# A change to a kernel

A Trainium2 kernel in Tile. Each change is traced through the code before it is run; then its result is given, and at the end why.

## The inputs

From the reference program:

~~~python
D_MODEL = 2048
BATCH = 1
SEQ = 256
DEPTH = 1
HEAD_DIM = 128
N_HEADS = D_MODEL // HEAD_DIM
N_HEADS_SB = N_HEADS // 2
N_HEADS_DIL = N_HEADS - N_HEADS_SB
D_SB = N_HEADS_SB * HEAD_DIM
D_DIL = N_HEADS_DIL * HEAD_DIM
QKV_WIDTH = 3 * (D_SB + D_DIL)
DILATED_BRANCHES = ((128, 1), (512, 4), (2048, 16))
QUERY_BLOCK = 128
D_FF = 5504
CONV_WIDTH = 3
ROPE_THETA = 10000.0
RMS_EPS = 1e-6
kernel_name = 'hybrid_stickbreaking_dilated_convffn_layer'
_drawn_inputs = setup_inputs
def setup_inputs(seed: int = 0) -> dict:
    key = jax.random.key(seed)
    ks = jax.random.split(key, 16)
    f32 = jnp.float32
    def gain(k, n):
        return 1.0 + 0.05 * jax.random.normal(k, (DEPTH, n), f32)
    return {
        'x': jax.random.normal(ks[0], (BATCH, SEQ, D_MODEL), f32),
        'pre_mix_gain': gain(ks[1], D_MODEL),
        'post_mix_gain': gain(ks[2], D_MODEL),
        'pre_ffn_gain': gain(ks[3], D_MODEL),
        'post_ffn_gain': gain(ks[4], D_MODEL),
        'w_in': jax.random.normal(ks[5], (DEPTH, D_MODEL, QKV_WIDTH), f32) * D_MODEL ** -0.5,
        'sb_out_gain': gain(ks[6], D_SB),
        'dil_out_gain': gain(ks[7], D_DIL),
        'w_out': jax.random.normal(ks[8], (DEPTH, D_SB + D_DIL, D_MODEL), f32) * (D_SB + D_DIL) ** -0.5,
        'w_up': jax.random.normal(ks[9], (DEPTH, D_MODEL, 2 * D_FF), f32) * D_MODEL ** -0.5,
        'conv_w': jax.random.normal(ks[10], (DEPTH, CONV_WIDTH, 2 * D_FF), f32) * CONV_WIDTH ** -0.5,
        'conv_b': 0.02 * jax.random.normal(ks[11], (DEPTH, 2 * D_FF), f32),
        'w_down': jax.random.normal(ks[12], (DEPTH, D_FF, D_MODEL), f32) * D_FF ** -0.5,
    }
def setup_inputs(seed=0):
    import zlib
    import numpy as np
    out = dict(_drawn_inputs(seed))
    spreads = {}
    factors = {'conv_b': 3.435}
    for name, (base, spread) in spreads.items():
        noise = np.random.default_rng([zlib.crc32(name.encode()), seed]).standard_normal(out[name].shape)
        drawn = base * np.exp(spread * noise) if base else spread * noise
        out[name] = __import__('jax').numpy.asarray(drawn.astype(out[name].dtype))
    for name, factor in factors.items():
        out[name] = (out[name] * factor).astype(out[name].dtype)
    return out
~~~

## The kernel

This version passes the check below. Parts that the changes do not touch are left out, as marked.

~~~python
from contextlib import ExitStack
import numpy as np
import concourse.bass as bass
import concourse.tile as tile
from concourse import mybir
from concourse._compat import with_exitstack
F32 = mybir.dt.float32
F32R = mybir.dt.float32r
BF16 = mybir.dt.bfloat16
AF = mybir.ActivationFunctionType
ALU = mybir.AluOpType
PSUM = bass.MemoryType.PSUM
P = 128
D = 2048
S = 256
KT = D // P
NH = 16
DFF = 5504
FT = DFF // P
EPS = 1e-6
RAW_BUFS = 5
SCALE = 128.0 ** -0.5
NEG = -1e30
C_TRI, C_LNC, C_COS, C_SIN, C_MSK, C_ID, C_END = 0, 128, 512, 768, 1024, 1152, 1280
P_PRE, P_HEAD, P_FFN, P_CW, P_CB, P_END = 0, 16, 32, 48, 48 + 258, 48 + 258 + 86
NPAIR = 10
PAIRS = [(4 * m, 4 * m + 1) for m in range(NPAIR)]
SINGLES = [k for k in range(FT) if not any(k in pr for pr in PAIRS)]
def _down_plan(cp):
    left = list(SINGLES)
    plan = [("one", left.pop(0)) for _ in range(0 if cp else 2)]
    for m in range(NPAIR):
        plan.append(("pair", m))
        plan += [("one", left.pop(0)) for _ in range(2 if cp or m < NPAIR - 1 else 0)]
    return plan + [("one", k) for k in left]
@with_exitstack
def layer_kernel(ctx: ExitStack, tc: tile.TileContext, a, out: bass.AP):
    nc = tc.nc
    V, A, T, G = nc.vector, nc.scalar, nc.tensor, nc.gpsimd
    cpool = ctx.enter_context(tc.tile_pool(name="cpool", bufs=1))
    wpool = ctx.enter_context(tc.tile_pool(name="wpool", bufs=3))
    small = ctx.enter_context(tc.tile_pool(name="small", bufs=4))
    ps_mm = ctx.enter_context(tc.tile_pool(name="ps_mm", bufs=4, space=PSUM))
    ps_at = ctx.enter_context(tc.tile_pool(name="ps_at", bufs=4, space=PSUM))
    pinned = [False]
    def pin(ins):
        if pinned[0]:
            tc.keep_in_program_order(ins)
        return ins
    HALF = 1024
    def load(src, w, piece=HALF):
        raws = []
        for lo in range(0, w, piece):
            n = min(piece, w - lo)
            raw = wpool.tile([P, n], F32, tag="raw", name="raw", bufs=RAW_BUFS, padded_shape=[P, HALF])
            nc.sync.dma_start(raw, src[:, lo:lo + n])
            raws.append(raw)
        return raws
    def split(raws):
        return [low(raw, high(raw)) for raw in raws]
    def high(raw):
        wh = wpool.tile([P, raw.shape[1]], F32R, tag="wh", name="wh", bufs=4, padded_shape=[P, HALF])
        pin(A.copy(wh, raw))
        return wh
    def low(raw, wh):
        wl = wpool.tile([P, raw.shape[1]], F32R, tag="wl", name="wl", bufs=4, padded_shape=[P, HALF])
        pin(V.tensor_tensor(wl, raw, wh.bitcast(F32), op=ALU.subtract))
        return wh, wl
    def mm_stationary(ps, parts, hi, lo):
        for i, (wh, wl) in enumerate(parts):
            for j in range(8):
                k = 8 * i + j
                ws = wh[:, j * P:(j + 1) * P]
                T.matmul(ps, ws, hi[:, k, :], start=(k == 0), stop=False)
                T.matmul(ps, ws, lo[:, k, :], start=False, stop=False)
            for j in range(8):
                k = 8 * i + j
                T.matmul(ps, wl[:, j * P:(j + 1) * P], hi[:, k, :], start=False, stop=(k == KT - 1))
    def mm_stationary_late(pair, hi, lo):
        for ps, parts in pair:
            for k in range(KT):
                for w in parts[k // 8]:
                    T.matmul(ps, w[:, k % 8 * P:(k % 8 + 1) * P], hi[:, k, :], start=(k == 0 and w is parts[0][0]), stop=False)
        for ps, parts in pair:
            for k in range(KT):
                T.matmul(ps, parts[k // 8][0][:, k % 8 * P:(k % 8 + 1) * P], lo[:, k, :], start=False, stop=(k == KT - 1))
    def mm_moving(ps, parts, hi, lo, k0, first, last, ts=(0, 1)):
        k1 = k0
        for i, (wh, wl) in enumerate(parts):
            n = wh.shape[1] // 512
            for t in ts:
                tc_ = slice(t * P, (t + 1) * P)
                for j in range(n):
                    k = k1 + j
                    ws = wh[:, j * 512:(j + 1) * 512]
                    T.matmul(ps[t], hi[:, k, tc_], ws, start=(first and i == 0 and j == 0), stop=False)
                    T.matmul(ps[t], lo[:, k, tc_], ws, start=False, stop=False)
                for j in range(n):
                    k = k1 + j
                    T.matmul(ps[t], hi[:, k, tc_], wl[:, j * 512:(j + 1) * 512], start=False,
                             stop=(last and i == len(parts) - 1 and j == n - 1))
            k1 += n
    def rstd_of(v, n):
        l = small.tile([P, n], F32, tag=f"rl{n}", name="rl")
        A.activation(l, v, AF.Ln)
        r0 = small.tile([P, n], F32, tag=f"r0{n}", name="r0")
        A.activation(r0, l, AF.Exp, scale=-0.5)
        q = small.tile([P, n], F32, tag=f"rq{n}", name="rq")
        V.tensor_tensor(q, r0, r0, op=ALU.mult)
        V.tensor_tensor(q, q, v, op=ALU.mult)
        V.tensor_scalar(q, q, -0.5, 1.5, op0=ALU.mult, op1=ALU.add)
        r = small.tile([P, n], F32, tag=f"rr{n}", name="rr")
        V.tensor_tensor(r, r0, q, op=ALU.mult)
        return r
    chunks = []
# ... lines 116 to 128 left out
    raws, parts_of, between = {}, {}, {}
    LOADS, SPLITS = 2, 1
    def ahead(i, splits=SPLITS):
        if i + LOADS >= len(chunks):
            down.load(2 * (i + 1 + LOADS - len(chunks)))
        if i + 1 == len(chunks):
            down.prepare(2)
        while len(raws) < min(len(chunks), i + 1 + LOADS):
            j = len(raws)
            if j in between:
                nc.sync.dma_start(*between[j])
            raws[j] = load(chunks[j][3], chunks[j][4])
        while len(parts_of) < min(len(chunks), i + 1 + splits):
            j = len(parts_of)
            parts_of[j] = split(raws[j])
        return parts_of[i]
    A.preload_act_table_set("natural_log_exp_and_others")
    gpre = cpool.tile([P, KT], F32, name="gpre")
    par = cpool.tile([P, P_END], F32, name="par")
    ident = cpool.tile([P, P], F32, name="ident")
    hT = [cpool.tile([P, KT, S], F32R, tag=f"hT{i}", name=f"hT{i}") for i in range(2)]
    phA = tc.tile_pool(name="phA", bufs=2)
    apool = phA.__enter__()
    cst = apool.tile([P, C_END - P], F32, name="cst", bufs=1)
    x1 = apool.tile([P, 2, D], F32, name="x1", bufs=1)
    x1_kept = nc.dram_tensor("x1_kept", (S, D), F32, kind="Internal").ap()
    mix = [apool.tile([P, NH, S], F32R, name=f"mix{i}", bufs=1) for i in range(2)]
    mg = apool.tile([P, 2, D], F32, name="mg", bufs=1)
    gbc = apool.tile([P, D], F32, name="gbc", bufs=1)
    xt = mg.rearrange("p t d -> p (t d)").rearrange("p (k s) -> p k s", k=KT)
    def load_x(lo, hi):
        nc.sync.dma_start(xt[:, lo:hi, :], a["xT"][:, lo * S:hi * S].rearrange("p (k s) -> p k s", k=hi - lo))
    def split_x(lo, hi):
        for k in range(lo, hi):
            gp = gpre[:, k:k + 1]
            A.activation(hT[0][:, k, :], xt[:, k, :], AF.Copy, scale=gp)
            V.scalar_tensor_tensor(hT[1][:, k, :], xt[:, k, :], gp, hT[0][:, k, :].bitcast(F32), op0=ALU.mult, op1=ALU.subtract)
    raws[0], parts_of[0] = [], []
    for k in range(4):
        raws[0] += load(chunks[0][3][:, k * 512:(k + 1) * 512], 512)
        load_x(k, k + 1)
        if k == 0:
            nc.sync.dma_start(gpre, a["par"][:, P_PRE:P_PRE + KT])
        split_x(k, k + 1)
        parts_of[0] += split(raws[0][k:k + 1])
    for i in range(1, 4):
        load_x(4 * i, 4 * i + 4)
        raws[i] = load(chunks[i][3], chunks[i][4])
        split_x(4 * i, 4 * i + 4)
        if i == 1:
            parts_of[1] = split(raws[1])
    between[4] = (x1[:, 0, :], a["x"][0:P, :])
    between[5] = (x1[:, 1, :], a["x"][P:S, :])
    between[6] = (cst, a["cst"][:, 0:C_ID])
    between[7] = (par, a["par"])
    nc.scalar.dma_start(ident, a["cst"][:, C_ID:C_END])
    negones = cpool.tile([P, P], F32, name="negones")
    G.memset(negones, -1.0)
    ones = cpool.tile([P, P], F32, name="ones")
    G.memset(ones, 1.0)
    tri = cpool.tile([P, P], F32R, name="tri")
    idb = cpool.tile([P, P], BF16, name="idb")
    mskb = cpool.tile([P, P], BF16, name="mskb")
    rB = apool.tile([P, 2, S], F32, name="rB", bufs=1)
    cosR = apool.tile([P, 2, S], F32, name="cosR", bufs=1)
    sinR = apool.tile([P, 2, S], F32, name="sinR", bufs=1)
    rstd1 = cpool.tile([P, 2], F32, name="rstd1")
    def along_rows(r, name):
        ps = ps_at.tile([P, S], F32, tag="at", name=name)
        for t in range(2):
            dg = small.tile([P, P], F32, tag="diag", name="diag", bufs=1)
# ... lines 200 to 202 left out
    def first_norm():
# ... lines 204 to 206 left out
        ss = small.tile([P, 2], F32, tag="ssx", name="ssx", bufs=1)
        for t in range(2):
            A.activation(gbc, x1[:, t, :], AF.Square, accum_out=ss[:, t:t + 1])
        v0 = small.tile([P, 2], F32, tag="vx", name="vx", bufs=1)
# ... lines 211 to 219 left out
    def finish_head(h, at, den):
        vt = vts[h // 4]
        hc = slice((h % 4) * P, (h % 4 + 1) * P)
        po = ps_at.tile([P, 2, P], F32, tag="at", name="po")
        T.matmul(po[:, 0, :], at[:, 0:P], vt[:, 0, hc], start=True, stop=True)
        T.matmul(po[:, 1, :], at[:, P:2 * P], vt[:, 0, hc], start=True, stop=False)
        T.matmul(po[:, 1, :], at[:, 2 * P:3 * P], vt[:, 1, hc], start=False, stop=True)
        hs = small.tile([P, 2], F32, tag="hs", name="hs")
        for t in range(2):
            jk = apool.tile([P, P], F32, tag="jk", name="jk")
            A.activation(jk, po[:, t, :], AF.Square, accum_out=hs[:, t:t + 1])
        v = small.tile([P, 2], F32, tag="hv", name="hv")
        if den is None:
            V.tensor_scalar(v, hs, 1.0 / P, EPS, op0=ALU.mult, op1=ALU.add)
        else:
            e2 = small.tile([P, 2], F32, tag="e2", name="e2")
            V.scalar_tensor_tensor(e2, den, EPS, den, op0=ALU.mult, op1=ALU.mult)
            V.scalar_tensor_tensor(v, hs, 1.0 / P, e2, op0=ALU.mult, op1=ALU.add)
        r = rstd_of(v, 2)
        on = apool.tile([P, 2, P], F32, tag="on", name="on")
        for t in range(2):
            V.tensor_scalar(on[:, t, :], po[:, t, :], r[:, t:t + 1], None, op0=ALU.mult)
        yield
        pt = ps_at.tile([P, S], F32, tag="at", name="pt")
        for t in range(2):
            T.transpose(pt[:, t * P:(t + 1) * P], on[:, t, :], ident)
        gp = par[:, P_HEAD + h:P_HEAD + h + 1]
        A.activation(mix[0][:, h, :], pt, AF.Copy, scale=gp)
        V.scalar_tensor_tensor(mix[1][:, h, :], pt, gp, mix[0][:, h, :].bitcast(F32), op0=ALU.mult, op1=ALU.subtract)
    def stick_head(h, ps):
        qk = apool.tile([P, 2, S], F32, tag="qk", name="qk", bufs=3)
        V.tensor_tensor(qk, ps, rB, op=ALU.mult)
        yield
        z = ps_at.tile([P, 3 * P], F32, tag="at", name="z")
        T.matmul(z[:, 0:S], qk[:, 1, 0:P], qk[:, 0, :], start=True, stop=False, skip_group_check=True)
        T.matmul(z[:, S:3 * P], qk[:, 1, P:S], qk[:, 0, P:S], start=False, stop=False, skip_group_check=True)
        T.matmul(z[:, 0:P], idb, mskb, start=False, stop=False, skip_group_check=True)
        T.matmul(z[:, S:3 * P], idb, mskb, start=False, stop=True, skip_group_check=True)
        e = apool.tile([P, 3 * P], F32, tag="t15", name="e", bufs=3)
        A.activation(e, z, AF.Abs)
        A.activation(e, e, AF.Exp, scale=-1.0)
        A.activation(e, e, AF.Ln, bias=1.0)
        sp = apool.tile([P, 3 * P], F32, tag="t15", name="sp", bufs=3)
        V.scalar_tensor_tensor(sp, z, 0.0, e, op0=ALU.max, op1=ALU.add)
        sph = apool.tile([P, 3 * P], F32R, tag="t2", name="sph", bufs=3, padded_shape=[P, 512])
        A.copy(sph, sp)
        spl = apool.tile([P, 3 * P], F32R, tag="t2", name="spl", bufs=3, padded_shape=[P, 512])
        V.tensor_tensor(spl, sp, sph.bitcast(F32), op=ALU.subtract)
        yield
        T.matmul(z, tri, sph, start=False, stop=False, skip_group_check=True)
        T.matmul(z, tri, spl, start=False, stop=False, skip_group_check=True)
        T.matmul(z[:, P:S], negones, sp[:, S:3 * P], start=False, stop=True, skip_group_check=True)
        at = apool.tile([P, 3 * P], F32, tag="atw", name="atw", bufs=3)
        A.activation(at, z, AF.Exp)
        yield
        yield from finish_head(h, at, None)
    def dilated_head(h, ps):
        rot = apool.tile([P, 2, S], F32, tag="t2", name="rot", bufs=3)
        A.copy(rot[0:64], ps[64:128])
        A.copy(rot[64:128], ps[0:64])
        qk = apool.tile([P, 2, S], F32, tag="qk", name="qk", bufs=3)
        V.tensor_tensor(qk, ps, cosR, op=ALU.mult)
        V.tensor_tensor(rot, rot, sinR, op=ALU.mult)
        V.tensor_tensor(qk, qk, rot, op=ALU.add)
        yield
        z = ps_at.tile([P, 3 * P], F32, tag="at", name="z")
        T.matmul(z[:, 0:P], qk[:, 0, 0:P], qk[:, 1, 0:P], start=True, stop=True)
        T.matmul(z[:, P:3 * P], qk[:, 0, P:S], qk[:, 1, :], start=True, stop=True)
        sm = apool.tile([P, 3 * P], F32, tag="t15", name="sm", bufs=3)
        m = small.tile([P, 2], F32, tag="m", name="m")
        den = small.tile([P, 2], F32, tag="den", name="den")
        for t, cs in ((0, slice(0, P)), (1, slice(P, 3 * P))):
            V.tensor_tensor_reduce(sm[:, cs], z[:, cs], cst[:, C_LNC + cs.start:C_LNC + cs.stop], scale=1.0, scalar=NEG,
                                   op0=ALU.add, op1=ALU.max, accum_out=m[:, t:t + 1])
        V.tensor_scalar(m, m, -1.0, None, op0=ALU.mult)
        for t, cs in ((0, slice(0, P)), (1, slice(P, 3 * P))):
            A.activation(sm[:, cs], sm[:, cs], AF.Exp, bias=m[:, t:t + 1], accum_out=den[:, t:t + 1])
        yield
        pt = ps_at.tile([P, 3 * P], F32, tag="at", name="ptw")
        for i in range(3):
            T.transpose(pt[:, i * P:(i + 1) * P], sm[:, i * P:(i + 1) * P], ident)
        at = apool.tile([P, 3 * P], F32, tag="atw", name="atw", bufs=3)
        A.copy(at, pt)
        yield
        yield from finish_head(h, at, den)
    class Rows:
        def __init__(self, dst, name):
            self.dst = dst
            self.ss = small.tile([P, 2, 4], F32, tag="ss" + name, name="ss" + name, bufs=1)
        def squares(self, ps, t, c):
            jk = wpool.tile([P, 512], BF16, tag="jks", name="jks", bufs=1)
            pin(A.activation(jk, ps, AF.Square, accum_out=self.ss[:, t, c:c + 1]))
        def take(self, ps, t, c):
            cs = slice(c * 512, (c + 1) * 512)
            pin(V.scalar_tensor_tensor(self.dst[:, t, cs], ps, -0.5, gbc[:, cs], op0=ALU.mult, op1=ALU.mult))
        def mean(self, t):
            v = small.tile([P, 1], F32, tag="rv", name="rv")
            jk = small.tile([P, 4], F32, tag="rj", name="rj")
            pin(V.tensor_scalar(jk, self.ss[:, t, :], 1.0 / D, EPS, op0=ALU.mult, op1=ALU.add, accum_out=v))
            r0 = small.tile([P, 1], F32, tag="rr", name="rr")
            pin(A.activation(r0, v, AF.Ln))
            pin(A.activation(r0, r0, AF.Exp, scale=-0.5))
            return v, r0
        def newton(self, v, r0):
            q = small.tile([P, 1], F32, tag="rq", name="rq")
            pin(V.scalar_tensor_tensor(q, r0, v, r0, op0=ALU.mult, op1=ALU.mult))
            r = small.tile([P, 1], F32, tag="rs", name="rs")
            pin(V.scalar_tensor_tensor(r, q, 3.0, r0, op0=ALU.subtract, op1=ALU.mult))
            return r
    def second_norm():
        rs = [sq.newton(*sq.mean(t)) for t in range(2)]
        r2B = cpool.tile([P, S], F32, name="r2B")
        V.tensor_scalar(r2B, along_rows(rs, "r2ps"), -0.5, None, op0=ALU.mult)
        return r2B
    active = []
    def step():
        for gen in list(active):
            if next(gen, "end") == "end":
                active.remove(gen)
    mm = {}
    rows = None
    up_u = {}
    r2B = None
    yt = None
    phB = None
    late = None
    LATE = 2
    gate = [None]
    pair = [None]
    def convolved(ps, p, s):
        f = FT * s + p
        cw = lambda n: par[:, P_CW + 3 * f + n:P_CW + 3 * f + n + 1]
        u = phB.tile([P, S], F32, tag="u", name="u")
        V.tensor_tensor(u, ps, r2B, op=ALU.mult)
        cv = phB.tile([P, S], F32, tag=f"cv{s}", name="cv")
        A.activation(cv, u, AF.Identity, scale=cw(2), bias=par[:, P_CB + f:P_CB + f + 1])
        V.scalar_tensor_tensor(cv[:, 1:], u[:, :S - 1], cw(1), cv[:, 1:], op0=ALU.mult, op1=ALU.add)
        V.scalar_tensor_tensor(cv[:, 2:], u[:, :S - 2], cw(0), cv[:, 2:], op0=ALU.mult, op1=ALU.add)
        if s == 0:
            A.activation(cv, cv, AF.Gelu_apprx_tanh)
            gate[0] = cv
        else:
            m, odd = p // 4, p % 4
            if p in SINGLES:
                n = SINGLES.index(p)
                V.tensor_tensor(cv, gate[0], cv, op=ALU.mult)
                A.copy(yt[0][:, n, :], cv)
                V.tensor_tensor(yt[1][:, n, :], cv, yt[0][:, n, :].bitcast(F32), op=ALU.subtract)
                return
            if odd == 0:
                pair[0] = phB.tile([P, 8, P], F32, tag="pair", name="pair", bufs=1)
            y = pair[0]
            V.tensor_tensor(y[:, 2 * odd:2 * odd + 2, :], gate[0], cv, op=ALU.mult)
            if odd == 1:
                a11, a21, a12, a22, s1, s2, s3, s4 = (y[:, j, :] for j in range(8))
                V.tensor_tensor(s1, a22, a21, op=ALU.subtract)
                V.tensor_tensor(s3, a11, a21, op=ALU.subtract)
                V.scalar_tensor_tensor(s2, s1, -1.0, a11, op0=ALU.mult, op1=ALU.subtract)
                V.tensor_tensor(s4, a12, s2, op=ALU.add)
                for dst, src in ((slice(0, 1), slice(0, 1)), (slice(1, 7), slice(2, 8))):
                    A.copy(yp[0][:, m, dst, :], y[:, src, :])
                    V.tensor_tensor(yp[1][:, m, dst, :], y[:, src, :], yp[0][:, m, dst, :].bitcast(F32), op=ALU.subtract)
    class Down:
        AHEAD = 3
        PAIR = (
# ... lines 385 to 389 left out
        ONE = ((4, 1, 0), (3, 0, 512), (2, 0, 0), (8, 1, 512))
        def __init__(self):
            self.units, self.tiles = [], []
            for cp in range(2):
                at = 0
                for kind, j in _down_plan(cp):
                    first = len(self.tiles)
                    n = 2 if kind == "pair" else 1
                    for _ in range(n):
                        self.tiles.append(a["w_dn"][cp, :, at:at + 1024])
                        at += 1024
                    if kind == "pair":
                        for what, prods in self.PAIR:
                            self.units.append((cp, what, j, first, prods))
                    else:
                        self.units.append((cp, "one", j, first, self.ONE))
            self.raws, self.parts, self.sums = [], [], {}
            self.left = {}
            for u in self.units:
                for bank, _, _ in u[4]:
                    self.left[u[0], bank] = self.left.get((u[0], bank), 0) + 1
            self.begun = set()
        def load(self, n):
            while len(self.raws) < min(len(self.tiles), n):
                raw = wpool.tile([P, HALF], F32, tag="raw", name="raw", bufs=RAW_BUFS, padded_shape=[P, HALF])
                nc.sync.dma_start(raw, self.tiles[len(self.raws)])
                self.raws.append(raw)
        def prepare(self, n):
            while len(self.parts) < min(len(self.units), n):
                cp, what, j, first, _ = self.units[len(self.parts)]
                self.load(first + 5)
                ra = self.raws[first]
                if what == "one":
                    src = ra
                else:
                    rb = self.raws[first + 1]
                    if what == "T13":
                        t13, t24 = spare[:, D:D + HALF], spare[:, D + HALF:]
                        self.sums = {"T13": t13, "T24": t24, "Rb": rb, "Ra": ra[:, 512:]}
                        b12 = ra[:, 0:512].rearrange("p (o c) -> p o c", o=1).broadcast_to([P, 2, 512])
                        two = lambda x: x.rearrange("p (o c) -> p o c", o=2)
                        V.tensor_tensor(two(t13), b12, two(rb), op=ALU.add)
                        V.tensor_tensor(t24[:, 0:512], t13[:, 0:512], rb[:, 512:], op=ALU.add)
                        V.tensor_tensor(t24[:, 512:], t24[:, 0:512], ra[:, 512:], op=ALU.add)
                    src = self.sums[what]
                self.parts.append(low(src, high(src)))
        def multiply(self, u, prods=None):
            cp, what, j, _, every = self.units[u]
            wh, wl = self.parts[u]
            for bank, row, c in every if prods is None else prods:
                if what == "one":
                    n = SINGLES.index(j)
                    hi, lo = (y[:, n, row * P:(row + 1) * P] for y in yt)
                else:
                    hi, lo = (y[:, j, row, :] for y in yp)
                ps = self.ps[bank]
                self.left[cp, bank] -= 1
                cs = slice(c, c + 512)
                T.matmul(ps, hi, wh[:, cs], start=(cp, bank) not in self.begun, stop=False)
                T.matmul(ps, lo, wh[:, cs], start=False, stop=False)
                T.matmul(ps, hi, wl[:, cs], start=False, stop=self.left[cp, bank] == 0)
                self.begun.add((cp, bank))
        def combine(self, cp):
            c0, c1 = slice(1024 * cp, 1024 * cp + 512), slice(1024 * cp + 512, 1024 * cp + 1024)
            p1, p5, p6, p7 = (self.ps[b] for b in (1, 5, 6, 7))
            A.copy(fg[:, 0, c0], p1)
            V.tensor_tensor(fg[:, 1, c0], p6, fg[:, 0, c0], op=ALU.add)
            V.tensor_tensor(fg[:, 0, c1], p5, fg[:, 1, c0], op=ALU.add)
            V.tensor_tensor(fg[:, 1, c0], p7, fg[:, 1, c0], op=ALU.add)
            V.tensor_tensor(fg[:, 1, c1], p5, fg[:, 1, c0], op=ALU.add)
        def close(self, cp, bank):
            t, c, op = {2: (0, 0, ALU.add), 3: (0, 1, ALU.subtract), 4: (1, 0, ALU.add), 8: (1, 1, ALU.subtract)}[bank]
            col = 2 * cp + c
            dst = fg[:, t, col * 512:(col + 1) * 512]
            V.tensor_tensor(dst, self.ps[bank], dst, op=op)
            rows.squares(dst, t, col)
            return lambda: rows.take(dst, t, col)
        def run(self):
            n = len(self.units) // 2
            last_pair = max(u for u in range(n) if self.units[u][1] != "one")
            for cp in range(2):
                self.ps = {b: ps_at.tile([P, 512], F32, tag="at", name=f"p{b}") for b in (5, 7, 6, 1)}
                self.ps |= {b: ps_mm.tile([P, 512], F32, tag="mm", name=f"p{b}") for b in (4, 3, 2, 8)}
                for u in range(cp * n, (cp + 1) * n - (3 if cp else 0)):
                    self.prepare(u + 1 + self.AHEAD)
                    self.multiply(u)
                    if u == cp * n + last_pair:
                        self.combine(cp)
                if cp == 0:
                    for b in (4, 3, 2, 8):
                        self.close(0, b)()
            u = 2 * n - 3
            self.prepare(2 * n)
            def put(t, lo, hi, r):
                V.scalar_tensor_tensor(fg[:, t, lo:hi], fg[:, t, lo:hi], r, x1s[2 * t + lo // HALF][:, lo % HALF:(hi - 1) % HALF + 1], op0=ALU.mult, op1=ALU.add)
                nc.sync.dma_start(out[t * P:(t + 1) * P, lo:hi], fg[:, t, lo:hi])
            x1s = []
            for h in range(4):
                x1s.append(wpool.tile([P, HALF], F32, tag="raw", name="x1b", bufs=RAW_BUFS, padded_shape=[P, HALF]))
                nc.sync.dma_start(x1s[h], x1_kept[h // 2 * P:(h // 2 + 1) * P, h % 2 * HALF:(h % 2 + 1) * HALF])
            for t, banks in ((0, (2, 3)), (1, (4, 8))):
                takes = []
                for b in banks:
                    for v in range(u, 2 * n):
                        self.multiply(v, [x for x in self.ONE if x[0] == b])
                    takes.append(self.close(1, b))
                vr = rows.mean(t)
                for take in takes:
                    take()
                r = rows.newton(*vr)
                cuts = (0, 512, 1024, 1536, 2048) if t == 0 else (0, 256, 1024, 1536, 2048)
                for lo, hi in zip(cuts, cuts[1:]):
                    put(t, lo, hi, r)
    down = Down()
    for i, (kind, p, s, _, w) in enumerate(chunks):
        parts = ahead(i, 0 if (kind, p, s) == ("out", 3, 3) else SPLITS)
        if kind == "v":
            if s == 0:
                mm["v"] = [ps_mm.tile([P, 512], F32, tag="mm", name="mmv") for _ in range(2)]
# ... lines 509 to 511 left out
        if kind in ("v", "qk") and late is not None:
            if late == 0:
# ... lines 514 to 516 left out
                vts[g] = apool.tile([P, 2, 512], F32, tag="vt", name="vt")
# ... lines 518 to 524 left out
        elif kind == "qk":
            if s == 0:
                mm["qk"] = ps_mm.tile([P, 2, S], F32, tag="mm", name="mmqk")
            mm_stationary(mm["qk"][:, s, :], parts, hT[0], hT[1])
            if s == 1:
                active.append(stick_head(p, mm["qk"]) if p < 8 else dilated_head(p, mm["qk"]))
        elif kind == "out":
            if s == 0:
                mm["out", p] = [ps_mm.tile([P, 512], F32, tag="mm", name="mmo") for _ in range(2)]
                if rows is None:
                    nc.sync.dma_start(gbc, a["gpost"][0:1, :].partition_broadcast(P))
                    rows = Rows(mg, "o")
# ... lines 537 to 545 left out
            else:
# ... lines 547 to 549 left out
                sq = Rows(None, "n")
                def square(t, *cs):
                    for c in cs:
                        sq.squares(x1[:, t, col(c)], t, c)
# ... lines 554 to 560 left out
                def turn(t, b):
                    if b not in pts:
                        pts[b] = ps_at.tile([P, 2, S], F32, tag="at", name="pth")
                    for j in range(2):
                        k = 2 * b + j
                        pin(T.transpose(pts[b][:, j, t * P:(t + 1) * P], x1[:, t, k * P:(k + 1) * P], ident))
                def highs(b, eng):
                    for j in range(2):
                        k = 2 * b + j
# ... lines 570 to 637 left out
                phB = ctx.enter_context(tc.tile_pool(name="phB", bufs=2))
                yt = [phB.tile([P, len(SINGLES), S], F32R, name=f"yt{i}", bufs=1) for i in range(2)]
                yp = [phB.tile([P, NPAIR, 7, P], F32R, name=f"yp{i}", bufs=1) for i in range(2)]
        else:
            ps = ps_mm.tile([P, S], F32, tag="mm", name="mmu")
            if p == 0 and s == 0:
                held = [(ps, parts)]
                continue
            if p == 0:
                held.append((ps, parts))
                mm_stationary_late(held, hT[0], hT[1])
                pinned[0] = True
                r2B = second_norm()
                pinned[0] = False
                convolved(held[0][0], 0, 0)
            else:
                mm_stationary(ps, parts, hT[0], hT[1])
            convolved(ps, p, s)
        step()
    spare = cpool.tile([P, 2 * D], F32, tag="hT1", name="spare")
    gbc = spare[:, 0:D]
    nc.sync.dma_start(gbc, a["gpost"][1:2, :].partition_broadcast(P))
    fg = cpool.tile([P, 2, D], F32, tag="hT0", name="fg")
    rows = Rows(fg, "d")
# ... lines 662 to 692 left out
    par = np.concatenate([
        cols(inp["pre_mix_gain"], KT), cols(heads, NH), cols(inp["pre_ffn_gain"], KT),
        np.asarray(inp["conv_w"])[0].reshape(3, 2 * FT, P).transpose(2, 1, 0).reshape(P, 6 * FT),
        cols(inp["conv_b"], 2 * FT)], 1)
    dn = np.asarray(inp["w_down"])[0].reshape(FT, P, 4, 512)
    blocks = []
    for cp in range(2):
# ... lines 700 to 717 left out
def kernel(**inputs):
# ... lines 719 to 722 left out
    aps = {n: nc.dram_tensor(f"in_{n}", v.shape, F32, kind="ExternalInput").ap() for n, v in arrays.items()}
    out = nc.dram_tensor("out_0", (S, D), F32, kind="ExternalOutput").ap()
# ... lines 725 to 729 left out
~~~

## The check

Each version is built for the chip and then run in the instruction-level simulator with its race detector on. The run must end, and the outputs must be finite and agree with the reference within bounds. A version can fail by a data race, a semaphore race, a deadlock, NaN or inf, wrong values, a read of memory that it has not written, or a refusal by the build. The simulator fills memory that was never written with NaN and refuses most reads of bytes that still belong to an earlier tile. Tile gives a tile its slot at its first write; tiles of one tag take their slots in the order in which the code first writes them, while other ready work may be reordered; a deadlock over slots is found when the kernel is built. The race detector takes semaphore waits and drains, with what follows from them, as order. Queue order serves between TensorE's matmuls and transposes, except in the row-tile case below; on another engine it does not order a compute instruction's write after an earlier compute instruction's read, whatever the distance. It also counts as data races, when nothing orders them, two engines on one PSUM bank and 32-partition quadrant, reads included; two matmuls from different row tiles of one tiling mode into one bank and quadrant; and two Pool instructions in which different Q7 cores both read or both write the same 16 partitions, the cores being counted from each operand's start partition. A wait on an engine's compute instruction covers its earlier compute instructions. Most reads of SBUF or PSUM bytes last written under another tensor's name are refused, padding included.

## Change 1, to the kernel above

~~~diff
--- before.py
+++ after.py
@@ -23,15 +23,17 @@
 NEG = -1e30
 C_TRI, C_LNC, C_COS, C_SIN, C_MSK, C_ID, C_END = 0, 128, 512, 768, 1024, 1152, 1280
 P_PRE, P_HEAD, P_FFN, P_CW, P_CB, P_END = 0, 16, 32, 48, 48 + 258, 48 + 258 + 86
-NPAIR = 10
-PAIRS = [(4 * m, 4 * m + 1) for m in range(NPAIR)]
+NPAIR = 11
+HELD = 4
+PAIRS = [(FT // NPAIR * m, FT // NPAIR * m + 1) for m in range(NPAIR)]
 SINGLES = [k for k in range(FT) if not any(k in pr for pr in PAIRS)]
 def _down_plan(cp):
     left = list(SINGLES)
     plan = [("one", left.pop(0)) for _ in range(0 if cp else 2)]
+    spread = len(left) - HELD
     for m in range(NPAIR):
         plan.append(("pair", m))
-        plan += [("one", left.pop(0)) for _ in range(2 if cp or m < NPAIR - 1 else 0)]
+        plan += [("one", left.pop(0)) for _ in range((m + 1) * spread // NPAIR - m * spread // NPAIR)]
     return plan + [("one", k) for k in left]
 @with_exitstack
 def layer_kernel(ctx: ExitStack, tc: tile.TileContext, a, out: bass.AP):
@@ -66,24 +68,28 @@
         wl = wpool.tile([P, raw.shape[1]], F32R, tag="wl", name="wl", bufs=4, padded_shape=[P, HALF])
         pin(V.tensor_tensor(wl, raw, wh.bitcast(F32), op=ALU.subtract))
         return wh, wl
-    def mm_stationary(ps, parts, hi, lo):
+    def mm_stationary(ps, parts, h):
         for i, (wh, wl) in enumerate(parts):
             for j in range(8):
                 k = 8 * i + j
-                ws = wh[:, j * P:(j + 1) * P]
-                T.matmul(ps, ws, hi[:, k, :], start=(k == 0), stop=False)
-                T.matmul(ps, ws, lo[:, k, :], start=False, stop=False)
+                T.matmul(ps, wh[:, j * P:(j + 1) * P], h[:, k, :, :], start=(k == 0), stop=False, skip_group_check=True)
             for j in range(8):
                 k = 8 * i + j
-                T.matmul(ps, wl[:, j * P:(j + 1) * P], hi[:, k, :], start=False, stop=(k == KT - 1))
-    def mm_stationary_late(pair, hi, lo):
+                T.matmul(ps[:, 0, :], wl[:, j * P:(j + 1) * P], h[:, k, 0, :], start=False, stop=(k == KT - 1), skip_group_check=True)
+    def mm_stationary_late(pair, h):
         for ps, parts in pair:
             for k in range(KT):
                 for w in parts[k // 8]:
-                    T.matmul(ps, w[:, k % 8 * P:(k % 8 + 1) * P], hi[:, k, :], start=(k == 0 and w is parts[0][0]), stop=False)
+                    T.matmul(ps[:, 0, :], w[:, k % 8 * P:(k % 8 + 1) * P], h[:, k, 0, :], start=(k == 0 and w is parts[0][0]), stop=False, skip_group_check=True)
         for ps, parts in pair:
             for k in range(KT):
-                T.matmul(ps, parts[k // 8][0][:, k % 8 * P:(k % 8 + 1) * P], lo[:, k, :], start=False, stop=(k == KT - 1))
+                T.matmul(ps[:, 1, :], parts[k // 8][0][:, k % 8 * P:(k % 8 + 1) * P], h[:, k, 1, :], start=False, stop=(k == KT - 1), skip_group_check=True)
+    def both(ps, pool, name):
+        half = pool.tile([P, S], F32, tag="half", name="half", bufs=1)
+        A.copy(half, ps[:, 1, :])
+        u = pool.tile([P, S], F32, tag=name, name=name)
+        V.tensor_tensor(u, ps[:, 0, :], half, op=ALU.add)
+        return u
     def mm_moving(ps, parts, hi, lo, k0, first, last, ts=(0, 1)):
         k1 = k0
         for i, (wh, wl) in enumerate(parts):
@@ -146,7 +152,8 @@
     gpre = cpool.tile([P, KT], F32, name="gpre")
     par = cpool.tile([P, P_END], F32, name="par")
     ident = cpool.tile([P, P], F32, name="ident")
-    hT = [cpool.tile([P, KT, S], F32R, tag=f"hT{i}", name=f"hT{i}") for i in range(2)]
+    hT2 = cpool.tile([P, KT, 2, S], F32R, tag="hT", name="hT")
+    hT = [hT2[:, :, i, :] for i in range(2)]
     phA = tc.tile_pool(name="phA", bufs=2)
     apool = phA.__enter__()
     cst = apool.tile([P, C_END - P], F32, name="cst", bufs=1)
@@ -156,21 +163,31 @@
     mg = apool.tile([P, 2, D], F32, name="mg", bufs=1)
     gbc = apool.tile([P, D], F32, name="gbc", bufs=1)
     xt = mg.rearrange("p t d -> p (t d)").rearrange("p (k s) -> p k s", k=KT)
-    def load_x(lo, hi):
-        nc.sync.dma_start(xt[:, lo:hi, :], a["xT"][:, lo * S:hi * S].rearrange("p (k s) -> p k s", k=hi - lo))
+    def load_x(lo, hi, eng=nc.sync):
+        eng.dma_start(xt[:, lo:hi, :], a["xT"][:, lo * S:hi * S].rearrange("p (k s) -> p k s", k=hi - lo))
     def split_x(lo, hi):
         for k in range(lo, hi):
             gp = gpre[:, k:k + 1]
             A.activation(hT[0][:, k, :], xt[:, k, :], AF.Copy, scale=gp)
             V.scalar_tensor_tensor(hT[1][:, k, :], xt[:, k, :], gp, hT[0][:, k, :].bitcast(F32), op0=ALU.mult, op1=ALU.subtract)
     raws[0], parts_of[0] = [], []
-    for k in range(4):
-        raws[0] += load(chunks[0][3][:, k * 512:(k + 1) * 512], 512)
-        load_x(k, k + 1)
-        if k == 0:
-            nc.sync.dma_start(gpre, a["par"][:, P_PRE:P_PRE + KT])
-        split_x(k, k + 1)
-        parts_of[0] += split(raws[0][k:k + 1])
+    nc.scalar.dma_start(gpre, a["par"][:, P_PRE:P_PRE + KT])
+    warm = cpool.tile([P, 512], BF16, name="warm")
+    V.memset(warm, 0.0)
+    idle = ps_at.tile([P, 512], F32, tag="at", name="idle")
+    for _ in range(8):
+        T.matmul(idle, warm[:, 0:P], warm, start=True, stop=True)
+    for lo, hi in ((0, 1), (1, 2), (2, 4)):
+        raws[0] += load(chunks[0][3][:, lo * 512:hi * 512], (hi - lo) * 512)
+        load_x(lo, hi, nc.scalar)
+        if lo == 0:
+            V.tensor_scalar(hT[0][:, 0, :], xt[:, 0, :], gpre[:, 0:1], None, op0=ALU.mult)
+            parts_of[0] += split(raws[0][-1:])
+            V.scalar_tensor_tensor(hT[1][:, 0, :], xt[:, 0, :], gpre[:, 0:1], hT[0][:, 0, :].bitcast(F32), op0=ALU.mult, op1=ALU.subtract)
+        else:
+            split_x(lo, hi)
+            parts_of[0] += split(raws[0][-1:])
+    nc.scalar.dma_start(ident, a["cst"][:, C_ID:C_END])
     for i in range(1, 4):
         load_x(4 * i, 4 * i + 4)
         raws[i] = load(chunks[i][3], chunks[i][4])
@@ -181,14 +198,13 @@
     between[5] = (x1[:, 1, :], a["x"][P:S, :])
     between[6] = (cst, a["cst"][:, 0:C_ID])
     between[7] = (par, a["par"])
-    nc.scalar.dma_start(ident, a["cst"][:, C_ID:C_END])
-    negones = cpool.tile([P, P], F32, name="negones")
+    negones = apool.tile([P, P], F32, name="negones", bufs=1)
     G.memset(negones, -1.0)
     ones = cpool.tile([P, P], F32, name="ones")
     G.memset(ones, 1.0)
-    tri = cpool.tile([P, P], F32R, name="tri")
-    idb = cpool.tile([P, P], BF16, name="idb")
-    mskb = cpool.tile([P, P], BF16, name="mskb")
+    tri = apool.tile([P, P], F32R, name="tri", bufs=1)
+    idb = apool.tile([P, P], BF16, name="idb", bufs=1)
+    mskb = apool.tile([P, P], BF16, name="mskb", bufs=1)
     rB = apool.tile([P, 2, S], F32, name="rB", bufs=1)
     cosR = apool.tile([P, 2, S], F32, name="cosR", bufs=1)
     sinR = apool.tile([P, 2, S], F32, name="sinR", bufs=1)
@@ -246,9 +262,8 @@
         gp = par[:, P_HEAD + h:P_HEAD + h + 1]
         A.activation(mix[0][:, h, :], pt, AF.Copy, scale=gp)
         V.scalar_tensor_tensor(mix[1][:, h, :], pt, gp, mix[0][:, h, :].bitcast(F32), op0=ALU.mult, op1=ALU.subtract)
-    def stick_head(h, ps):
-        qk = apool.tile([P, 2, S], F32, tag="qk", name="qk", bufs=3)
-        V.tensor_tensor(qk, ps, rB, op=ALU.mult)
+    def stick_head(h, qk):
+        V.tensor_tensor(qk, qk, rB, op=ALU.mult)
         yield
         z = ps_at.tile([P, 3 * P], F32, tag="at", name="z")
         T.matmul(z[:, 0:S], qk[:, 1, 0:P], qk[:, 0, :], start=True, stop=False, skip_group_check=True)
@@ -273,12 +288,11 @@
         A.activation(at, z, AF.Exp)
         yield
         yield from finish_head(h, at, None)
-    def dilated_head(h, ps):
+    def dilated_head(h, qk):
         rot = apool.tile([P, 2, S], F32, tag="t2", name="rot", bufs=3)
-        A.copy(rot[0:64], ps[64:128])
-        A.copy(rot[64:128], ps[0:64])
-        qk = apool.tile([P, 2, S], F32, tag="qk", name="qk", bufs=3)
-        V.tensor_tensor(qk, ps, cosR, op=ALU.mult)
+        A.copy(rot[0:64], qk[64:128])
+        A.copy(rot[64:128], qk[0:64])
+        V.tensor_tensor(qk, qk, cosR, op=ALU.mult)
         V.tensor_tensor(rot, rot, sinR, op=ALU.mult)
         V.tensor_tensor(qk, qk, rot, op=ALU.add)
         yield
@@ -303,19 +317,20 @@
         yield
         yield from finish_head(h, at, den)
     class Rows:
-        def __init__(self, dst, name):
+        def __init__(self, dst, name, blocks=4):
             self.dst = dst
-            self.ss = small.tile([P, 2, 4], F32, tag="ss" + name, name="ss" + name, bufs=1)
+            self.ss = small.tile([P, 2, blocks], F32, tag="ss" + name, name="ss" + name, bufs=1)
         def squares(self, ps, t, c):
             jk = wpool.tile([P, 512], BF16, tag="jks", name="jks", bufs=1)
+            jk = jk[:, 0:ps.shape[-1]]
             pin(A.activation(jk, ps, AF.Square, accum_out=self.ss[:, t, c:c + 1]))
         def take(self, ps, t, c):
             cs = slice(c * 512, (c + 1) * 512)
             pin(V.scalar_tensor_tensor(self.dst[:, t, cs], ps, -0.5, gbc[:, cs], op0=ALU.mult, op1=ALU.mult))
-        def mean(self, t):
+        def mean(self, t, n=4):
             v = small.tile([P, 1], F32, tag="rv", name="rv")
-            jk = small.tile([P, 4], F32, tag="rj", name="rj")
-            pin(V.tensor_scalar(jk, self.ss[:, t, :], 1.0 / D, EPS, op0=ALU.mult, op1=ALU.add, accum_out=v))
+            jk = small.tile([P, n], F32, tag="rj", name="rj", padded_shape=[P, 5])
+            pin(V.tensor_scalar(jk, self.ss[:, t, 0:n], 1.0 / D, EPS, op0=ALU.mult, op1=ALU.add, accum_out=v))
             r0 = small.tile([P, 1], F32, tag="rr", name="rr")
             pin(A.activation(r0, v, AF.Ln))
             pin(A.activation(r0, r0, AF.Exp, scale=-0.5))
@@ -349,8 +364,8 @@
     def convolved(ps, p, s):
         f = FT * s + p
         cw = lambda n: par[:, P_CW + 3 * f + n:P_CW + 3 * f + n + 1]
-        u = phB.tile([P, S], F32, tag="u", name="u")
-        V.tensor_tensor(u, ps, r2B, op=ALU.mult)
+        u = both(ps, phB, "u")
+        V.tensor_tensor(u, u, r2B, op=ALU.mult)
         cv = phB.tile([P, S], F32, tag=f"cv{s}", name="cv")
         A.activation(cv, u, AF.Identity, scale=cw(2), bias=par[:, P_CB + f:P_CB + f + 1])
         V.scalar_tensor_tensor(cv[:, 1:], u[:, :S - 1], cw(1), cv[:, 1:], op0=ALU.mult, op1=ALU.add)
@@ -359,7 +374,7 @@
             A.activation(cv, cv, AF.Gelu_apprx_tanh)
             gate[0] = cv
         else:
-            m, odd = p // 4, p % 4
+            m, odd = p // (FT // NPAIR), p % (FT // NPAIR)
             if p in SINGLES:
                 n = SINGLES.index(p)
                 V.tensor_tensor(cv, gate[0], cv, op=ALU.mult)
@@ -405,9 +420,11 @@
                         self.units.append((cp, "one", j, first, self.ONE))
             self.raws, self.parts, self.sums = [], [], {}
             self.left = {}
-            for u in self.units:
+            for i, u in enumerate(self.units):
                 for bank, _, _ in u[4]:
-                    self.left[u[0], bank] = self.left.get((u[0], bank), 0) + 1
+                    last = bank == 8 and i >= len(self.units) - HELD
+                    for key in ((1, 8, 0), (1, 8, 256)) if last else ((u[0], bank),):
+                        self.left[key] = self.left.get(key, 0) + 1
             self.begun = set()
         def load(self, n):
             while len(self.raws) < min(len(self.tiles), n):
@@ -424,7 +441,7 @@
                 else:
                     rb = self.raws[first + 1]
                     if what == "T13":
-                        t13, t24 = spare[:, D:D + HALF], spare[:, D + HALF:]
+                        t13, t24 = room[:, 3, 0:HALF], room[:, 3, HALF:]
                         self.sums = {"T13": t13, "T24": t24, "Rb": rb, "Ra": ra[:, 512:]}
                         b12 = ra[:, 0:512].rearrange("p (o c) -> p o c", o=1).broadcast_to([P, 2, 512])
                         two = lambda x: x.rearrange("p (o c) -> p o c", o=2)
@@ -433,73 +450,90 @@
                         V.tensor_tensor(t24[:, 512:], t24[:, 0:512], ra[:, 512:], op=ALU.add)
                     src = self.sums[what]
                 self.parts.append(low(src, high(src)))
-        def multiply(self, u, prods=None):
+        def multiply(self, u, prods=None, lo=0, hi=512):
             cp, what, j, _, every = self.units[u]
             wh, wl = self.parts[u]
             for bank, row, c in every if prods is None else prods:
                 if what == "one":
                     n = SINGLES.index(j)
-                    hi, lo = (y[:, n, row * P:(row + 1) * P] for y in yt)
+                    yh, yl = (y[:, n, row * P:(row + 1) * P] for y in yt)
                 else:
-                    hi, lo = (y[:, j, row, :] for y in yp)
-                ps = self.ps[bank]
-                self.left[cp, bank] -= 1
-                cs = slice(c, c + 512)
-                T.matmul(ps, hi, wh[:, cs], start=(cp, bank) not in self.begun, stop=False)
-                T.matmul(ps, lo, wh[:, cs], start=False, stop=False)
-                T.matmul(ps, hi, wl[:, cs], start=False, stop=self.left[cp, bank] == 0)
-                self.begun.add((cp, bank))
+                    yh, yl = (y[:, j, row, :] for y in yp)
+                key = (cp, bank) if hi - lo == 512 else (cp, bank, lo)
+                ps = self.ps[key[1:]]
+                self.left[key] -= 1
+                cs = slice(c + lo, c + hi)
+                T.matmul(ps, yh, wh[:, cs], start=key not in self.begun, stop=False)
+                T.matmul(ps, yl, wh[:, cs], start=False, stop=False)
+                T.matmul(ps, yh, wl[:, cs], start=False, stop=self.left[key] == 0)
+                self.begun.add(key)
         def combine(self, cp):
             c0, c1 = slice(1024 * cp, 1024 * cp + 512), slice(1024 * cp + 512, 1024 * cp + 1024)
-            p1, p5, p6, p7 = (self.ps[b] for b in (1, 5, 6, 7))
+            p1, p5, p6, p7 = (self.ps[b,] for b in (1, 5, 6, 7))
             A.copy(fg[:, 0, c0], p1)
             V.tensor_tensor(fg[:, 1, c0], p6, fg[:, 0, c0], op=ALU.add)
             V.tensor_tensor(fg[:, 0, c1], p5, fg[:, 1, c0], op=ALU.add)
             V.tensor_tensor(fg[:, 1, c0], p7, fg[:, 1, c0], op=ALU.add)
             V.tensor_tensor(fg[:, 1, c1], p5, fg[:, 1, c0], op=ALU.add)
-        def close(self, cp, bank):
+        def close(self, cp, bank, lo=0, hi=512):
             t, c, op = {2: (0, 0, ALU.add), 3: (0, 1, ALU.subtract), 4: (1, 0, ALU.add), 8: (1, 1, ALU.subtract)}[bank]
             col = 2 * cp + c
-            dst = fg[:, t, col * 512:(col + 1) * 512]
-            V.tensor_tensor(dst, self.ps[bank], dst, op=op)
-            rows.squares(dst, t, col)
-            return lambda: rows.take(dst, t, col)
+            dst = fg[:, t, col * 512 + lo:col * 512 + hi]
+            V.tensor_tensor(dst, self.ps[(bank,) if hi - lo == 512 else (bank, lo)], dst, op=op)
+            rows.squares(dst, t, col + (1 if lo else 0))
+            return lambda eng: eng.tensor_tensor(dst, dst, gbc[:, col * 512 + lo:col * 512 + hi], op=ALU.mult)
         def run(self):
             n = len(self.units) // 2
             last_pair = max(u for u in range(n) if self.units[u][1] != "one")
+            later = []
             for cp in range(2):
-                self.ps = {b: ps_at.tile([P, 512], F32, tag="at", name=f"p{b}") for b in (5, 7, 6, 1)}
-                self.ps |= {b: ps_mm.tile([P, 512], F32, tag="mm", name=f"p{b}") for b in (4, 3, 2, 8)}
-                for u in range(cp * n, (cp + 1) * n - (3 if cp else 0)):
+                self.ps = {(b,): ps_at.tile([P, 512], F32, tag="at", name=f"p{b}") for b in (5, 7, 6, 1)}
+                self.ps |= {(b,): ps_mm.tile([P, 512], F32, tag="mm", name=f"p{b}") for b in (4, 3, 2, 8)}
+                for u in range(cp * n, (cp + 1) * n - (HELD if cp else 0)):
                     self.prepare(u + 1 + self.AHEAD)
                     self.multiply(u)
                     if u == cp * n + last_pair:
                         self.combine(cp)
+                    if later and self.units[u][1] == "one":
+                        later.pop(0)(V)
                 if cp == 0:
-                    for b in (4, 3, 2, 8):
-                        self.close(0, b)()
-            u = 2 * n - 3
+                    later = [self.close(0, b) for b in (4, 3, 2, 8)]
+            u = 2 * n - HELD
             self.prepare(2 * n)
-            def put(t, lo, hi, r):
-                V.scalar_tensor_tensor(fg[:, t, lo:hi], fg[:, t, lo:hi], r, x1s[2 * t + lo // HALF][:, lo % HALF:(hi - 1) % HALF + 1], op0=ALU.mult, op1=ALU.add)
-                nc.sync.dma_start(out[t * P:(t + 1) * P, lo:hi], fg[:, t, lo:hi])
+            held = range(u, 2 * n)
+            last = fg[:, 1, 1536:2048]
+            V.tensor_tensor(last, last, self.ps[8,], op=ALU.subtract)
+            self.ps |= {(8, lo): ps_at.tile([P, 256], F32, tag="at", name="p9") for lo in (0, 256)}
             x1s = []
             for h in range(4):
                 x1s.append(wpool.tile([P, HALF], F32, tag="raw", name="x1b", bufs=RAW_BUFS, padded_shape=[P, HALF]))
                 nc.sync.dma_start(x1s[h], x1_kept[h // 2 * P:(h // 2 + 1) * P, h % 2 * HALF:(h % 2 + 1) * HALF])
-            for t, banks in ((0, (2, 3)), (1, (4, 8))):
-                takes = []
-                for b in banks:
-                    for v in range(u, 2 * n):
-                        self.multiply(v, [x for x in self.ONE if x[0] == b])
-                    takes.append(self.close(1, b))
-                vr = rows.mean(t)
-                for take in takes:
-                    take()
-                r = rows.newton(*vr)
-                cuts = (0, 512, 1024, 1536, 2048) if t == 0 else (0, 256, 1024, 1536, 2048)
-                for lo, hi in zip(cuts, cuts[1:]):
-                    put(t, lo, hi, r)
+            def put(t, lo, hi, r):
+                x = x1s[2 * t + lo // HALF][:, lo % HALF:(hi - 1) % HALF + 1]
+                V.scalar_tensor_tensor(fg[:, t, lo:hi], fg[:, t, lo:hi], r, x, op0=ALU.mult, op1=ALU.add)
+                nc.sync.dma_start(out[t * P:(t + 1) * P, lo:hi], fg[:, t, lo:hi])
+            def products(bank, lo=0, hi=512):
+                for v in held:
+                    self.multiply(v, [x for x in self.ONE if x[0] == bank], lo, hi)
+            for b in (2, 3):
+                products(b)
+                self.close(1, b)(G)
+            r = rows.newton(*rows.mean(0))
+            products(4)
+            put(0, 0, 1024, r)
+            take = self.close(1, 4)
+            put(0, 1024, 1536, r)
+            take(G)
+            products(8, 0, 256)
+            put(0, 1536, 2048, r)
+            self.close(1, 8, 0, 256)(G)
+            products(8, 256, 512)
+            take = self.close(1, 8, 256, 512)
+            mean = rows.mean(1, 5)
+            take(V)
+            r = rows.newton(*mean)
+            for lo, hi in ((0, 256), (256, 1024), (1024, 1536), (1536, 2048)):
+                put(1, lo, hi, r)
     down = Down()
     for i, (kind, p, s, _, w) in enumerate(chunks):
         parts = ahead(i, 0 if (kind, p, s) == ("out", 3, 3) else SPLITS)
@@ -523,11 +557,15 @@
         if kind == "v":
             pass
         elif kind == "qk":
+            ps = ps_mm.tile([P, 2, S], F32, tag="mm", name="mmqk")
+            mm_stationary(ps, parts, hT2)
             if s == 0:
-                mm["qk"] = ps_mm.tile([P, 2, S], F32, tag="mm", name="mmqk")
-            mm_stationary(mm["qk"][:, s, :], parts, hT[0], hT[1])
+                qk = apool.tile([P, 2, S], F32, tag="qk", name="qk", bufs=3)
+            half = apool.tile([P, S], F32, tag="half", name="half")
+            A.copy(half, ps[:, 1, :])
+            V.tensor_tensor(qk[:, s, :], ps[:, 0, :], half, op=ALU.add)
             if s == 1:
-                active.append(stick_head(p, mm["qk"]) if p < 8 else dilated_head(p, mm["qk"]))
+                active.append(stick_head(p, qk) if p < 8 else dilated_head(p, qk))
         elif kind == "out":
             if s == 0:
                 mm["out", p] = [ps_mm.tile([P, 512], F32, tag="mm", name="mmo") for _ in range(2)]
@@ -639,26 +677,26 @@
                 yt = [phB.tile([P, len(SINGLES), S], F32R, name=f"yt{i}", bufs=1) for i in range(2)]
                 yp = [phB.tile([P, NPAIR, 7, P], F32R, name=f"yp{i}", bufs=1) for i in range(2)]
         else:
-            ps = ps_mm.tile([P, S], F32, tag="mm", name="mmu")
+            ps = ps_mm.tile([P, 2, S], F32, tag="mm", name="mmu")
             if p == 0 and s == 0:
                 held = [(ps, parts)]
                 continue
             if p == 0:
                 held.append((ps, parts))
-                mm_stationary_late(held, hT[0], hT[1])
+                mm_stationary_late(held, hT2)
                 pinned[0] = True
                 r2B = second_norm()
                 pinned[0] = False
                 convolved(held[0][0], 0, 0)
             else:
-                mm_stationary(ps, parts, hT[0], hT[1])
+                mm_stationary(ps, parts, hT2)
             convolved(ps, p, s)
         step()
-    spare = cpool.tile([P, 2 * D], F32, tag="hT1", name="spare")
-    gbc = spare[:, 0:D]
+    room = cpool.tile([P, 4, D], F32, tag="hT", name="room")
+    fg, gbc = room[:, 0:2, :], room[:, 2, :]
     nc.sync.dma_start(gbc, a["gpost"][1:2, :].partition_broadcast(P))
-    fg = cpool.tile([P, 2, D], F32, tag="hT0", name="fg")
-    rows = Rows(fg, "d")
+    V.tensor_scalar(gbc, gbc, -0.5, None, op0=ALU.mult)
+    rows = Rows(fg, "d", 5)
     tc.keep_in_program_order(A.preload_act_table_set("natural_log_exp_and_others"))
     down.run()
 def _constants():
~~~

### Trace

1. Hunks, in order.
 - Plan: `NPAIR` 11, `HELD` 4, new `PAIRS` stride, new spread of singles.
 - `mm_stationary` and `mm_stationary_late`: one [P,2,S] bank per tile, hi product in half 0 and lo product in half 1. `both` adds the halves.
 - `hT2` replaces the two hT tiles.
 - Start-up: DMAs on the scalar queue, `warm`/`idle` matmuls, chunk 0 in three pieces.
 - `negones`, `tri`, `idb` and `mskb` move to `apool`.
 - Heads take an SBUF `qk`.
 - `Rows` gets a block count. `mean` gets `n`.
 - `convolved` uses `both` and stride 3.
 - `Down`: keys become tuples, bank 8's held part is split in two, takes run on V or G, and the tail is rewritten.
 - `room` replaces `spare` and `fg`; gbc is pre-scaled by -0.5.

2. Plan. 43//11 = 3, so the pairs are (0,1),(3,4)…(30,31). SINGLES are 2,5,…,32 (11 of them) and 33..42 (10), 21 in all; 22+21 = 43. For cp 0, two are popped, `spread` = 19-4 = 15, and four remain. For cp 1, `spread` = 17 and four remain. Does `last_pair`, found in cp 0, fit cp 1? Ones before the last pair: cp 0 has 2+150//11 = 15, cp 1 has 170//11 = 15. The index is the same, and 2+4 ones follow in both, so `combine(1)` precedes the held units. In `convolved`, p=31 gives m=10, odd=1; p=32 is a single. The host packing in `_laid_out` is left out, so whether it follows `PAIRS` cannot be read.

3. PSUM bits. `mm_stationary` at k=0 writes all 512 columns with start, which sets every bit; later hi/lo products add to both halves and `wl` adds to half 0. In the late form, start at k=0 covers half 0 only. Does half 1 start from stale data? The Trainium skill's PSUM page says a first matmul clears the bits of the whole 2 KiB bank, so the first `ps[:, 1, :]` product overwrites and the rest add. No later start hits that bank, since the other `held` tile has its own. One half never gets stop; that flag has no effect on the chip, and `z[:, 0:S]` in `stick_head` is likewise read with no stop. Shapes [P,2,S] agree with `h[:, k, :, :]`.

4. Reads of the two halves. `A.copy(half, ps[:, 1, :])` and `V.tensor_tensor(u, ps[:, 0, :], half…)` touch one bank from two engines. Can they collide? V consumes `half`, so it waits on A's completion. V has one PSUM input. The next user of the slot waits on both.

5. `hT2` as views: `hT[0][:, k, :]` is a contiguous run of 256. Each k is written in both halves before chunk matmuls use it. For k=0, V writes the F32R hi part and later subtracts it, in tracked order. `highs` and `lows` are left out; they index the same 3-D shape.

6. Start-up. Pieces of 512, 512 and 1024 give n = 1, 1, 2 in `mm_moving`, which advances `k1`, so k 0..3 are covered. wh slots: three, then two for chunk 1 against four slots; the fifth waits for the first piece's products, which need only k=0 of hT, already earlier on V. No cycle. `warm` is memset before use; `idle` is never read and its slot frees after eight matmuls. `gpre` arrives by a tracked DMA.

7. Heads. `qk` is first written at s=0, multiplied at s=1's step, and read by `z` at the next step: at most two are live against three slots. The rB multiply stays at its old place in the code. `A.copy(rot[0:64], qk[64:128])` is a 64-partition move from a quadrant start, and V's in-place multiply waits for those reads. `tri`, `idb`, `mskb` and `negones` appear only in `stick_head` among printed lines, before `phA` ends; `along_rows` is left out.

8. Space in the phB phase, bytes per partition.
 - cpool: 64+1568+512+32768+1024+512+32+1024 = 37504.
 - wpool: 20480+16384+16384+1024 = 54272.
 - small: 512+512+64+384+256+128+640 = 2496.
 - phB: yt 43008, yp 78848, u 2048, cv 4096, half 1024, pair 4096 = 133120.
 
 The total is 227392. By the same count the passing version used 223808 (yp +7168, yt -4096, half +1024, warm +1024, moved constants -1536, `ssd` +32, less the -32 of rounding at most), already above 208 KiB, so the 16 KiB scratch is evidently not withheld here. Against 224 KiB = 229376 there are 1984 bytes left.

9. Correction to step 8: there is no rounding credit; growth is 7168-4096+1024+1024-1536+32 = 3616, so the earlier figure is 223776. The conclusion is unchanged. The phA phase is about 120832+94272 = 215104, smaller.

10. `room`: [4,2048] fp32 = 32768, equal to hT. `prepare(2)` runs before `room` exists; does it touch it? cp 0 begins with two "one" units, so no. gbc is DMA-written, then scaled. fg rows are written by `combine` before any read. t13/t24 fill row 3 exactly.

11. Keys. `left` counts the held bank-8 products under (1,8,0) and (1,8,256), the other bank-8 products of cp 1 under (1,8), and everything else under its own (cp, bank). In `multiply` a 256-wide call gives key (1,8,lo) and `key[1:]` = (8,lo), present in `self.ps`. (1,8) reaches zero at unit u-1, a "one". First trip (1,8,0): start true in its own bank. Columns 512+256..1024 fit `wh`. The p9 tiles take `at` slots freed by `combine(1)`.

12. Sign of bank 8. `last` becomes d - pA; `close` gives pB - (d - pA) = pA + pB - d, as the old single subtraction did. Columns: 2*1+1 = 3, so 1536:2048 in halves.

13. Scaling. `take` once applied -0.5·gain; now gbc holds -0.5·gain and the lambda multiplies. Newton's (q-3)·r0 needs exactly that. The four `later` takes run on the first four ones of cp 1 (17 available), before any `put`. Squares precede each take. `ss` column 4 of t=0 is never written; is it read? `mean(0)` reads 0:4 and `mean(1, 5)` has all five.

14. Tail. Held parts u..u+3 occupy the four wh and four wl slots, with nothing claimed after them. The x1s take raw slots whose readers, `prepare(2 * n)`, came earlier. G's operands are all SBUF and start at partition 0, so Q7 cores keep to their own partitions; V's `put` waits on them through the tile. `put(0,0,1024)` slices 0:1024 of x1s[0], and `put(0,1536,2048)` slices 512:1024 of x1s[1].

15. Pair preparation with one single between pairs instead of two: raws load in order and each prepare needs only tiles first and first+1, so five slots suffice. Sums are overwritten only after the previous pair's units are prepared.

16. No fault follows from the printed lines. The riskiest new access is the lo product into `ps[:, 1, :]` with no start, closed by `start=(k == 0 and w is parts[0][0])` clearing that bank. What remains is the narrow SBUF margin and the unseen host packing. The forecast is a pass.

Verdict before the run: it passes the check (chance of passing: 80 in 100).

### Result

The version passed the check.

## Why change 1 passed

A near version read memory that it had not written, or went out of bounds:

~~~text
RuntimeError: Attempt to read data for sbuf tensor ident_73 (id: 8) accessed memory that's uninitialized
~~~

From that version to this one (the hunks that bear on the fault; 5 others are left out):

~~~diff
--- before.py
+++ after.py
@@ -188,4 +188,5 @@
             split_x(lo, hi)
             parts_of[0] += split(raws[0][-1:])
+    nc.scalar.dma_start(ident, a["cst"][:, C_ID:C_END])
     for i in range(1, 4):
         load_x(4 * i, 4 * i + 4)
@@ -198,5 +199,4 @@
     between[6] = (cst, a["cst"][:, 0:C_ID])
     between[7] = (par, a["par"])
-    between[8] = (ident, a["cst"][:, C_ID:C_END])
     negones = apool.tile([P, P], F32, name="negones", bufs=1)
     G.memset(negones, -1.0)
~~~

`ident` survives because its only printed load, `nc.scalar.dma_start(ident, a["cst"][:, C_ID:C_END])`, is written in the start-up code, before the chunk loop. Tile draws its dependences from the order in which accesses are written, so every later reader waits for that DMA.

The near version queued the load as `between[8]`. `ahead(i)` issues an entry only when `j` reaches it, while `len(raws) < i + 1 + LOADS` with `LOADS` 2, so entry 8 goes out at i = 6. A reader written before that gets no wait. The message, `ident_73` … `uninitialized`, shows such a read. It does not name the reader. Likely it is in `first_norm`; those lines and the call of `first_norm` are left out. The rule is the check's refusal of unwritten bytes, together with the code's write order.

The rest holds in the printed code. The `start=True` product of each tile clears the bits of the whole bank (the Trainium skill, PSUM), so the lo half is overwritten first and then accumulates. The earlier bank-8 sum is subtracted from `last` before `close` subtracts the result from the two `p9` tiles, each in its own bank.

On a chip. No chip run of this version is shown, and a pass in the simulator leaves that open.

The trace in hindsight. The forecast was right. Steps 3, 11 and 12 closed the main accumulation risks. None followed the moved `ident` load: step 6 traced the chunk pieces, the wh slots, `gpre`, `warm` and `idle`, but not `ident`.

Step 8's "223808" is false: 227392 - 3616 = 223776, which step 9 restores. Step 15's "one single between pairs instead of two" is false: in both halves the count is one or two, and for cp 0 at m = 2 it is 45//11 - 30//11 = 2.

Step 5 guessed how `highs` and `lows` index, and steps 2 and 16 left the host packing open. The pass settles that packing, and that the SBUF total is accepted by the build.

To carry over. When a constant's load moves into or out of a table of deferred DMAs such as `between`, work out the trip at which it is issued and check that every reader is written after it.
